# Odd layer: reordering of the pool-branch projections, the first partial output projection and the PSUM banks they use

A Trainium2 kernel in Tile, reviewed for correctness before it was run.

## The reference

~~~python
import math
import jax, jax.numpy as jnp
from jax import lax
import numpy as np
D_MODEL = 1024
BATCH = 1
SEQ = 512
DEPTH = 2
DEC_BATCH = 1
DEC_SEQ = 256
PAST_LEN = 128
N_EVEN = (DEPTH + 1) // 2
N_ODD = DEPTH // 2
HY_WIDTH = D_MODEL // 2
HY_SHORT = 3
HY_EMB = 33
HY_BANDS = (HY_EMB - 1) // 2
HY_FILT = 64
HY_INNER = 2
HY_MAX_DECAY = math.log(1e-2) / 0.3
HY_MIN_DECAY = math.log(1e-2) / 1.5
MLA_HEADS = 8
MLA_NOPE = 64
MLA_ROPE = 32
MLA_V = 64
MLA_Q_RANK = 384
MLA_KV_RANK = 256
ROPE_THETA = 10000.0
Q_BLOCK = 128
EVEN_IN = 3 * HY_WIDTH + MLA_Q_RANK + MLA_KV_RANK + MLA_ROPE
EVEN_MIX = HY_WIDTH + MLA_HEADS * MLA_V
CF_WIDTH = D_MODEL // 2
CF_KERNEL = 31
POOL_WIDTH = D_MODEL // 2
POOL_WINDOWS = (2, 4, 8, 16)
POOL_GROUP = POOL_WIDTH // len(POOL_WINDOWS)
ODD_IN = 2 * CF_WIDTH + POOL_WIDTH
ODD_MIX = CF_WIDTH + POOL_WIDTH
D_FF = 4 * D_MODEL
DN_ALPHA = (2 * DEPTH) ** 0.25
DN_BETA = (8 * DEPTH) ** -0.25
LN_EPS = 1e-5
RMS_EPS = 1e-6
kernel_name = 'hyena_mla_conformer_pool_deepnorm_encoder'
def layer_norm(x, g, b):
    xf = x.astype(jnp.float32)
    mu = jnp.mean(xf, axis=-1, keepdims=True)
    var = jnp.mean(jnp.square(xf - mu), axis=-1, keepdims=True)
    return ((xf - mu) * lax.rsqrt(var + LN_EPS) * g + b).astype(x.dtype)
def rms_norm(x, g):
    xf = x.astype(jnp.float32)
    return (xf * lax.rsqrt(jnp.mean(jnp.square(xf), axis=-1, keepdims=True) + RMS_EPS) * g).astype(x.dtype)
def depthwise_conv(x, w, b):
    k, c = w.shape
    y = lax.conv_general_dilated(x, w.reshape(k, 1, c).astype(x.dtype), window_strides=(1,),
                                 padding=[(k // 2, k // 2)],
                                 dimension_numbers=('NWC', 'WIO', 'NWC'),
                                 feature_group_count=c)
    return y + b
def rope_tables(L):
    inv = 1.0 / (ROPE_THETA ** (jnp.arange(0, MLA_ROPE, 2, dtype=jnp.float32) / MLA_ROPE))
    ang = jnp.arange(L, dtype=jnp.float32)[:, None] * inv[None, :]
    return jnp.cos(ang), jnp.sin(ang)
def apply_rope(x, cos, sin):
    x1, x2 = jnp.split(x, 2, axis=-1)
    cos = cos.astype(x.dtype)
    sin = sin.astype(x.dtype)
    return jnp.concatenate([x1 * cos - x2 * sin, x2 * cos + x1 * sin], axis=-1)
def hyena_filter(L, w1, b1, w_inner, b_inner, freq, w_out):
    f32 = jnp.float32
    t = jnp.linspace(0.0, 1.0, L, dtype=f32)[:, None]
    ang = 2.0 * math.pi * jnp.arange(L, dtype=f32)[:, None] / L
    bands = jnp.linspace(1e-4, HY_BANDS - 1, HY_BANDS, dtype=f32)[None, :]
    feats = jnp.concatenate([t, jnp.cos(bands * ang), -jnp.sin(bands * ang)], axis=-1)
    h = jnp.sin(freq * (feats @ w1 + b1))
    for i in range(HY_INNER):
        h = jnp.sin(freq * (h @ w_inner[i] + b_inner[i]))
    k = (h @ w_out).astype(f32)
    deltas = jnp.abs(jnp.linspace(HY_MIN_DECAY, HY_MAX_DECAY, HY_WIDTH, dtype=f32))
    decay = jnp.exp(-t * deltas)
    h_f = k[:, :HY_WIDTH] * decay
    h_b = k[:, HY_WIDTH:] * decay
    return jnp.concatenate([h_f, jnp.zeros((1, HY_WIDTH), f32), h_b[:0:-1]], axis=0)
def hyena_mix(u, conv_w, conv_b, w1, b1, w_inner, b_inner, freq, w_out, skip):
    L = u.shape[1]
    uc = depthwise_conv(u, conv_w, conv_b)
    x0, x1, v = jnp.split(uc, 3, axis=-1)
    z = (x1 * v).astype(jnp.float32)
    g = hyena_filter(L, w1, b1, w_inner, b_inner, freq, w_out)
    n = 2 * L
    zf = jnp.fft.rfft(z, n=n, axis=1)
    gf = jnp.fft.rfft(g, n=n, axis=0)
    y = jnp.fft.irfft(zf * gf[None], n=n, axis=1)[:, :L]
    y = y + z * skip
    return x0 * y.astype(x0.dtype)
def mla_mix(p, q_norm, w_uq, kv_norm, w_ukv):
    B, L, _ = p.shape
    cq, ckv, k_rope = jnp.split(p, [MLA_Q_RANK, MLA_Q_RANK + MLA_KV_RANK], axis=-1)
    q = (rms_norm(cq, q_norm) @ w_uq).reshape(B, L, MLA_HEADS, MLA_NOPE + MLA_ROPE)
    kv = (rms_norm(ckv, kv_norm) @ w_ukv).reshape(B, L, MLA_HEADS, MLA_NOPE + MLA_V)
    q_nope, q_rope = q[..., :MLA_NOPE], q[..., MLA_NOPE:]
    k_nope, v = kv[..., :MLA_NOPE], kv[..., MLA_NOPE:]
    cos, sin = rope_tables(L)
    q_rope = apply_rope(q_rope, cos[:, None, :], sin[:, None, :])
    k_rope = apply_rope(k_rope, cos, sin)
    scale = (MLA_NOPE + MLA_ROPE) ** -0.5
    nb = L // Q_BLOCK
    def to_blocks(a):
        return jnp.moveaxis(a.reshape(B, nb, Q_BLOCK, *a.shape[2:]), 1, 0)
    def attend(qs):
        qn, qr = qs
        s = (jnp.einsum('bqhd,bkhd->bhqk', qn, k_nope).astype(jnp.float32)
             + jnp.einsum('bqhr,bkr->bhqk', qr, k_rope).astype(jnp.float32))
        pr = jax.nn.softmax(s * scale, axis=-1)
        return jnp.einsum('bhqk,bkhd->bqhd', pr.astype(v.dtype), v)
    o = lax.map(attend, (to_blocks(q_nope), to_blocks(q_rope)))
    return jnp.moveaxis(o, 0, 1).reshape(B, L, MLA_HEADS * MLA_V)
def conformer_mix(u, dw_w, dw_b, ln_g, ln_b):
    a, gate = jnp.split(u, 2, axis=-1)
    h = a * jax.nn.sigmoid(gate)
    h = depthwise_conv(h, dw_w, dw_b)
    h = layer_norm(h, ln_g, ln_b)
    return jax.nn.silu(h)
def pool_mix(u, pool_w, pool_scale):
    B, L, _ = u.shape
    uf = u.astype(jnp.float32)
    cs = jnp.concatenate([jnp.zeros((B, 1, POOL_WIDTH), jnp.float32), jnp.cumsum(uf, axis=1)], axis=1)
    pos = jnp.arange(L)
    outs = []
    for gi, w in enumerate(POOL_WINDOWS):
        lo = w // 2
        hi = w - 1 - lo
        start = jnp.clip(pos - lo, 0, L)
        end = jnp.clip(pos + hi + 1, 0, L)
        sl = slice(gi * POOL_GROUP, (gi + 1) * POOL_GROUP)
        c = cs[..., sl]
        mean = (jnp.take(c, end, axis=1) - jnp.take(c, start, axis=1)) / (end - start).astype(jnp.float32)[None, :, None]
        d = (mean - uf[..., sl]).astype(u.dtype)
        outs.append(d @ pool_w[gi])
    return jnp.concatenate(outs, axis=-1) * pool_scale
def even_mixer(x, w, i):
    p = x @ w['ev_w_in'][i]
    hy = hyena_mix(p[..., :3 * HY_WIDTH], w['hy_conv_w'][i], w['hy_conv_b'][i],
                   w['hy_filt_w1'][i], w['hy_filt_b1'][i], w['hy_filt_w_inner'][i],
                   w['hy_filt_b_inner'][i], w['hy_filt_freq'][i], w['hy_filt_w_out'][i],
                   w['hy_skip'][i])
    at = mla_mix(p[..., 3 * HY_WIDTH:], w['mla_q_norm'][i], w['mla_w_uq'][i],
                 w['mla_kv_norm'][i], w['mla_w_ukv'][i])
    return jnp.concatenate([hy, at], axis=-1) @ w['ev_w_out'][i]
def odd_mixer(x, w, i):
    p = x @ w['od_w_in'][i] + w['od_b_in'][i]
    cf = conformer_mix(p[..., :2 * CF_WIDTH], w['cf_dw_w'][i], w['cf_dw_b'][i],
                       w['cf_ln_g'][i], w['cf_ln_b'][i])
    pl = pool_mix(p[..., 2 * CF_WIDTH:], w['pool_w'][i], w['pool_scale'][i])
    return jnp.concatenate([cf, pl], axis=-1) @ w['od_w_out'][i] + w['od_b_out'][i]
def trunk(x, w):
    for layer in range(DEPTH):
        i = layer // 2
        if layer % 2 == 0:
            mix = even_mixer(x, w, i)
        else:
            mix = odd_mixer(x, w, i)
        x = layer_norm(DN_ALPHA * x + mix, w['ln1_g'][layer], w['ln1_b'][layer])
        h = jnp.square(jax.nn.relu(x @ w['mlp_w1'][layer])) @ w['mlp_w2'][layer]
        x = layer_norm(DN_ALPHA * x + h, w['ln2_g'][layer], w['ln2_b'][layer])
    return x
def setup_inputs(seed: int = 0) -> dict:
    key = jax.random.key(seed)
    ks = iter(jax.random.split(key, 64))
    def nrm(shape, scale):
        return scale * jax.random.normal(next(ks), shape, jnp.float32)
    def gain(shape):
        return 1.0 + nrm(shape, 0.01)
    return {
        'x_prompt': nrm((BATCH, SEQ, D_MODEL), 1.0),
        'x_sample': nrm((DEC_BATCH, DEC_SEQ, D_MODEL), 1.0),
        'ev_w_in': nrm((N_EVEN, D_MODEL, EVEN_IN), D_MODEL ** -0.5),
        'hy_conv_w': nrm((N_EVEN, HY_SHORT, 3 * HY_WIDTH), HY_SHORT ** -0.5),
        'hy_conv_b': nrm((N_EVEN, 3 * HY_WIDTH), 0.01),
        'hy_filt_w1': nrm((N_EVEN, HY_EMB, HY_FILT), HY_EMB ** -0.5),
        'hy_filt_b1': nrm((N_EVEN, HY_FILT), 0.1),
        'hy_filt_w_inner': nrm((N_EVEN, HY_INNER, HY_FILT, HY_FILT), HY_FILT ** -0.5),
        'hy_filt_b_inner': nrm((N_EVEN, HY_INNER, HY_FILT), 0.1),
        'hy_filt_freq': 1.0 + nrm((N_EVEN, HY_FILT), 0.1),
        'hy_filt_w_out': nrm((N_EVEN, HY_FILT, 2 * HY_WIDTH), HY_FILT ** -0.5),
        'hy_skip': nrm((N_EVEN, HY_WIDTH), 1.0),
        'mla_q_norm': gain((N_EVEN, MLA_Q_RANK)),
        'mla_w_uq': nrm((N_EVEN, MLA_Q_RANK, MLA_HEADS * (MLA_NOPE + MLA_ROPE)), MLA_Q_RANK ** -0.5),
        'mla_kv_norm': gain((N_EVEN, MLA_KV_RANK)),
        'mla_w_ukv': nrm((N_EVEN, MLA_KV_RANK, MLA_HEADS * (MLA_NOPE + MLA_V)), MLA_KV_RANK ** -0.5),
        'ev_w_out': nrm((N_EVEN, EVEN_MIX, D_MODEL), EVEN_MIX ** -0.5 * DN_BETA),
        'od_w_in': nrm((N_ODD, D_MODEL, ODD_IN), D_MODEL ** -0.5),
        'od_b_in': nrm((N_ODD, ODD_IN), 0.01),
        'cf_dw_w': nrm((N_ODD, CF_KERNEL, CF_WIDTH), CF_KERNEL ** -0.5),
        'cf_dw_b': nrm((N_ODD, CF_WIDTH), 0.01),
        'cf_ln_g': gain((N_ODD, CF_WIDTH)),
        'cf_ln_b': nrm((N_ODD, CF_WIDTH), 0.01),
        'pool_w': nrm((N_ODD, len(POOL_WINDOWS), POOL_GROUP, POOL_GROUP), POOL_GROUP ** -0.5),
        'pool_scale': 1.0 + nrm((N_ODD, POOL_WIDTH), 0.1),
        'od_w_out': nrm((N_ODD, ODD_MIX, D_MODEL), ODD_MIX ** -0.5 * DN_BETA),
        'od_b_out': nrm((N_ODD, D_MODEL), 0.01),
        'ln1_g': gain((DEPTH, D_MODEL)),
        'ln1_b': nrm((DEPTH, D_MODEL), 0.01),
        'mlp_w1': nrm((DEPTH, D_MODEL, D_FF), D_MODEL ** -0.5),
        'mlp_w2': nrm((DEPTH, D_FF, D_MODEL), D_FF ** -0.5 * DN_BETA),
        'ln2_g': gain((DEPTH, D_MODEL)),
        'ln2_b': nrm((DEPTH, D_MODEL), 0.01),
    }
def reference(x_prompt, x_sample, ev_w_in, hy_conv_w, hy_conv_b, hy_filt_w1, hy_filt_b1,
              hy_filt_w_inner, hy_filt_b_inner, hy_filt_freq, hy_filt_w_out, hy_skip,
              mla_q_norm, mla_w_uq, mla_kv_norm, mla_w_ukv, ev_w_out,
              od_w_in, od_b_in, cf_dw_w, cf_dw_b, cf_ln_g, cf_ln_b, pool_w, pool_scale,
              od_w_out, od_b_out, ln1_g, ln1_b, mlp_w1, mlp_w2, ln2_g, ln2_b):
    w = {
        'ev_w_in': ev_w_in, 'hy_conv_w': hy_conv_w, 'hy_conv_b': hy_conv_b,
        'hy_filt_w1': hy_filt_w1, 'hy_filt_b1': hy_filt_b1,
        'hy_filt_w_inner': hy_filt_w_inner, 'hy_filt_b_inner': hy_filt_b_inner,
        'hy_filt_freq': hy_filt_freq, 'hy_filt_w_out': hy_filt_w_out, 'hy_skip': hy_skip,
        'mla_q_norm': mla_q_norm, 'mla_w_uq': mla_w_uq, 'mla_kv_norm': mla_kv_norm,
        'mla_w_ukv': mla_w_ukv, 'ev_w_out': ev_w_out,
        'od_w_in': od_w_in, 'od_b_in': od_b_in, 'cf_dw_w': cf_dw_w, 'cf_dw_b': cf_dw_b,
        'cf_ln_g': cf_ln_g, 'cf_ln_b': cf_ln_b, 'pool_w': pool_w, 'pool_scale': pool_scale,
        'od_w_out': od_w_out, 'od_b_out': od_b_out,
        'ln1_g': ln1_g, 'ln1_b': ln1_b, 'mlp_w1': mlp_w1, 'mlp_w2': mlp_w2,
        'ln2_g': ln2_g, 'ln2_b': ln2_b,
    }
    y_prompt = trunk(x_prompt, w)
    y_sample = trunk(x_sample, w)
    return (y_prompt, y_sample)
_first_inputs = setup_inputs
def setup_inputs(seed=0):
    import zlib
    import numpy as np
    out = dict(_first_inputs(seed))
    spreads = {}
    factors = {'hy_conv_b': 4.596,
     'mla_q_norm': 8.0,
     'mla_kv_norm': 8.0,
     'od_b_in': 52.069,
     'cf_dw_b': 44.621,
     'cf_ln_g': 64.0,
     'cf_ln_b': 64.0,
     'pool_scale': 2.688,
     'od_b_out': 34.659,
     'ln1_g': 12.715,
     'ln1_b': 12.757,
     'ln2_g': 15.451,
     'ln2_b': 15.36}
    for name, (base, spread) in spreads.items():
        noise = np.random.default_rng([zlib.crc32(name.encode()), seed]).standard_normal(out[name].shape)
        drawn = base * np.exp(spread * noise) if base else spread * noise
        out[name] = __import__('jax').numpy.asarray(drawn.astype(out[name].dtype))
    for name, factor in factors.items():
        out[name] = (out[name] * factor).astype(out[name].dtype)
    return out
_narrow_inputs = setup_inputs
def setup_inputs(seed=0):
    out = dict(_narrow_inputs(seed))
    wider = {'cf_ln_g': 10.9,
     'cf_ln_b': 10.01,
     'od_b_out': 4.69,
     'ln1_g': 3.12,
     'ln2_g': 3.61,
     'ln2_b': 3.58}
    for name, times in wider.items():
        mean = out[name].mean()
        out[name] = (mean + times * (out[name] - mean)).astype(out[name].dtype)
    return out
_drawn_inputs = setup_inputs
def setup_inputs(seed=0):
    import zlib
    import numpy as np
    out = dict(_drawn_inputs(seed))
    spreads = {}
    factors = {}
    for name, (base, spread) in spreads.items():
        noise = np.random.default_rng([zlib.crc32(name.encode()), seed]).standard_normal(out[name].shape)
        drawn = base * np.exp(spread * noise) if base else spread * noise
        out[name] = __import__('jax').numpy.asarray(drawn.astype(out[name].dtype))
    for name, factor in factors.items():
        out[name] = (out[name] * factor).astype(out[name].dtype)
    return out
~~~

## The kernel before

This version passed the check below.

Parts that the change does not touch are left out, as marked.

~~~python
import math
from contextlib import ExitStack
import numpy as np
import concourse.bass as bass
import concourse.tile as tile
from concourse import mybir
from concourse.masks import make_identity
F32 = mybir.dt.float32
F32R = mybir.dt.float32r
AF = mybir.ActivationFunctionType
ALU = mybir.AluOpType
AX = mybir.AxisListType
P = 128
D = 1024
KD = D // P
LP, LS = 512, 256
T = LP + LS
NT = T // P
SEQS = ((0, LP), (LP, LS))
FF = 4096
ALPHA = float(4.0 ** 0.25)
LN_EPS = 1e-5
RMS_EPS = 1e-6
QSCALE = float(96 ** -0.5)
CK = 31
PADC = CK // 2
WINS = (2, 4, 8, 16)
TWO_PI = 2.0 * math.pi
RC1 = 6.28125
RC2 = float(np.float32(TWO_PI - RC1))
RMAGIC = 12582912.0
LAG = 3
FOI = 1
AHEAD = 4
NZ = 16
MU = '12'
MS = 'dddd'
RB = 5
SB = 1
SQB = 3
FT = 'hhhhhdhdhhhdhhdhhdhhhhhd'
WM = 'pddddd'
WH = 'ddppdpddppdd'
GC = '000000100000'
QW = 'pd'
YL = 'ddddpddpdddd'
PM = 'dpdpdpdpdpdpdpdpdpdpdpppdpdpdpdpdpdp'
ZL = "dddddd"
S1 = "sv fn fa ck cq"
S2 = "x0 tp zc0 zc1"
NV = ((20, 20, 22, 23), (23, 23, 23, 23))
NA = ((40, 40, 40, 40), (40, 40, 40, 40))
GRP = ((0, 384), (384, 384))
C_CW, C_CB, C_QN, C_KN, C_FI = 0, 36, 48, 51, 53
C_BI, C_DW, C_DB, C_CG, C_CBB, C_PS = 57, 69, 193, 197, 201, 205
NCOL = 209
# ... lines 57 to 123 left out
def _layout(i):
# ... lines 125 to 150 left out
    out["w_pool"] = g["pool_w"][0].transpose(1, 0, 2).reshape(P, 512)
    out["w_oo"] = _moving_units(g["od_w_out"][0])
    for l in range(2):
        out[f"w1_{l}"] = _feature_units(g["mlp_w1"][l])
# ... lines 155 to 181 left out
class _Encoder:
# ... lines 183 to 186 left out
    def pool(self, name, bufs=1, side=None, space=None, reuse="tile"):
# ... lines 188 to 194 left out
        return self.tc.tile_pool(name=name, bufs=bufs, **kw)
    def t(self, pool, shape, tag, dt=F32, bufs=None):
        self.n += 1
        kw = {} if bufs is None else {"bufs": bufs}
        return pool.tile(shape, dt, tag=tag, name=f"{tag}_{self.n}", **kw)
    def bank(self, use):
        tags = use if self.paired else {"a": "as", "b": "bo"}.get(use, use)
        return self.t(self.psum, [P, 512], tags[self.turn(use) % len(tags)], bufs=2)
    def bank2(self, tag):
        return self.t(self.psum, [P, 512], tag, bufs=2)
    def turn(self, use):
# ... lines 206 to 209 left out
            self.nc.scalar.activation(dst, src, AF.Copy)
        elif eng == "pool":
            self.nc.gpsimd.tensor_copy(dst, src)
        else:
            self.nc.vector.tensor_copy(dst, src)
    def lo(self, dst, src, hi, eng="dve"):
        e = self.nc.vector if eng == "dve" else self.nc.gpsimd
        e.tensor_tensor(out=dst, in0=src, in1=hi.bitcast(F32), op=ALU.subtract)
    def split(self, h, l, src, he="act", le="dve"):
        self.hi(h, src, he)
        self.lo(l, src, h, le)
    def ring(self):
        self.nw += 1
        return self.rings[self.nw % len(self.rings)]
    def raw(self, pool):
        return self.t(pool, [P, 1024], "raw", bufs=self.nraw[pool])
    def weights(self, src, n=1024, le="dve", soon=True):
        with self.tc.high_priority() if soon else ExitStack():
            pool = self.ring()
            raw = self.raw(pool)
            self.nc.sync.dma_start(raw[:, :n], src)
            h = self.t(pool, [P, 1024], "wh", F32R)
            l = self.t(pool, [P, 1024], "wl", F32R)
            self.split(h[:, :n], l[:, :n], raw[:, :n], le=le)
        return h, l
    def presplit(self, name, src):
        v = self.t(self.dr, [2, P, 1024], "ps")
        for q, w in enumerate(self.weights(src, soon=False)):
            self.nc.sync.dma_start(v[q], w.bitcast(F32))
        self.ready[name] = v
    def load_ready(self, name):
        with self.tc.high_priority():
            pool = self.ring()
            w = [self.t(pool, [P, 1024], g, F32R) for g in ("wh", "wl")]
            for q, v in enumerate(w):
                self.nc.sync.dma_start(v.bitcast(F32), self.ready[name][q])
        return w
    def mm3(self, out, a, b, start, stop):
        mm = self.nc.tensor.matmul
        mm(out, a[0], b[0], start=start, stop=False)
        mm(out, a[0], b[1], start=False, stop=False)
        mm(out, a[1], b[0], start=False, stop=stop)
    def col(self, c):
        c -= self.col0
        return self.cols[:, c : c + 1]
    def load_cols(self, pool, a, b):
        self.col0 = a
        self.cols = self.t(pool, [P, b - a], "cols")
        self.nc.sync.dma_start(self.cols, self.d["cols"][:, a:b])
    def feature_tile(self, out, wu, x, off, n):
        wh, wl = (w.rearrange("p (k m) -> p k m", k=KD) for w in wu)
        for k in range(KD):
            xs = [q[:, k % 4, off : off + n] for q in x[k // 4]]
            self.mm3(out, (wh[:, k], wl[:, k]), xs, k == 0, k == KD - 1)
    def quads(self, pool, tag="quad"):
        return [
            tuple(self.t(pool, [P, 4, T], tag, F32R) for _ in range(2)) for _ in range(2)
        ]
    def run(self):
        tc = self.tc
        with self.pool("cp") as self.cp, self.pool("dr", space=bass.MemoryType.DRAM) as self.dr:
            self.setup()
            tail = ExitStack()
            self.psum = tail.enter_context(self.pool("ps", space=bass.MemoryType.PSUM))
            self.turns, self.paired = {}, False
            ra = tail.enter_context(self.pool("ra", 2))
            self.rings, self.nraw[ra] = [ra], 2
            with self.pool("mx", 4, side="right") as mx:
                mix = self.even_mixer(mx)
                tok = tail.enter_context(self.pool("tok"))
                rb = tail.enter_context(self.pool("rb", 3))
                self.rings, self.nraw[rb], self.nw = [ra, ra, rb, rb, rb], 1, 4
                xs = ExitStack()
                xp = xs.enter_context(self.pool("xp", 4))
                self.acc = [self.t(tok, [P, D], f"acc{t}") for t in range(NT)]
                with self.pool("l1") as lp:
                    x = self.out_proj_even(mix, xp, lp)
            d = self.d
            later = [(("w_oi", i), d["w_oi"][i]) for i in range(12)]
            later += [(("w_oo", c, kp), d["w_oo"][c, kp]) for c in range(2) for kp in (2, 3, 0, 1)]
            self.ready = {}
            x = self.mlp(0, x, 2, xp, later)
            with ExitStack() as rs:
                with self.pool("o2") as o2:
                    odd = self.odd_mixer(x, xp, o2)
                    xp2 = rs.enter_context(self.pool("xp2", 4, side="right"))
                    with self.pool("l2") as lp:
                        x = self.out_proj_odd(odd, xp2, lp)
                xs.close()
                self.mlp(1, x, 6, None, [])
# ... lines 300 to 335 left out
    def stats(self, t, pool):
# ... lines 337 to 342 left out
        return mv
    def layer_norm(self, t, rows, pool, xq, bank):
        nc = self.nc
        acc, mv = self.acc[t], self.stats(t, pool)
# ... lines 347 to 368 left out
        for h in (1, 0):
            ps = self.bank(bank)
            for j in range(4):
                k = 4 * h + j
                nc.tensor.transpose(ps[:, j * P : j * P + P], acc[:, k * P : k * P + P], self.ident)
            src = ps.rearrange("p (j t) -> p j t", j=4)
            self.split(xq[h][0][:, :, t * P : t * P + P], xq[h][1][:, :, t * P : t * P + P], src)
    def proj_part(self, ps, mix, t, ws, kps, first, last):
        for i, kp in enumerate(kps):
            for j in range(2):
                k = 2 * kp + j
                a = [q[:, k % 4, t * P : t * P + P] for q in mix[k // 4]]
                b = [w[:, j * 512 : j * 512 + 512] for w in ws[kp]]
                self.mm3(ps, a, b, first and i + j == 0, last and i == len(kps) - 1 and j == 1)
    def proj_add(self, ps, t, c):
        av = self.acc[t][:, c * 512 : c * 512 + 512]
        self.nc.vector.scalar_tensor_tensor(out=av, in0=av, scalar=ALPHA, in1=ps, op0=ALU.mult, op1=ALU.add)
    def proj_weights(self, name, c, kps):
        if name == "w_oo":
            return {kp: self.load_ready((name, c, kp)) for kp in kps}
        return {kp: self.weights(self.d[name][c, kp]) for kp in kps}
    def out_proj_even(self, mix, xp, lp):
        self.site = 0
        nc = self.nc
        xq = self.quads(xp)
        for c in range(2):
            ws = self.proj_weights("w_eo", c, range(4))
            for t in range(NT):
                nc.sync.dma_start(self.acc[t][:, c * 512 : c * 512 + 512], self.d["xtok"][t][:, c * 512 : c * 512 + 512])
            if c == 1:
                rows = self.ln_rows(lp, 0)
            for t in range(NT):
                ps = self.bank("b")
                self.proj_part(ps, mix, t, ws, range(4), True, True)
                self.proj_add(ps, t, c)
                if c == 1 and t >= LAG:
                    self.layer_norm(t - LAG, rows, lp, xq, "b")
        for t in range(NT - LAG, NT):
            self.layer_norm(t, rows, lp, xq, "b")
        return xq
    def out_proj_odd(self, odd, xp, lp):
        self.site = 2
        mix, ws, norm = odd
        xq = self.quads(xp)
        rows = self.ln_rows(lp, 4)
        def full(t, c):
            ps = self.bank("ab")
            self.proj_part(ps, mix, t, ws, (2, 3, 0, 1), True, True)
            self.proj_add(ps, t, c)
        pss = [self.bank("ab") for t in range(4)]
        for t, ps in enumerate(pss):
            self.proj_part(ps, mix, t, ws, (3, 0, 1), True, False)
        for t, ps in enumerate(pss):
            self.proj_part(ps, mix, t, ws, (2,), False, True)
            self.proj_add(ps, t, 0)
        ws = self.proj_weights("w_oo", 1, (2, 3, 0, 1))
        for t in range(4):
            full(t, 1)
        norm(1)
        for i, (t, c) in enumerate(((4, 1), (5, 1), (4, 0), (5, 0))):
            if i == 2:
                ws = self.proj_weights("w_oo", 0, (2, 3, 0, 1))
            full(t, c)
            self.layer_norm(i, rows, lp, xq, "so")
        for t in (4, 5):
            self.layer_norm(t, rows, lp, xq, "so")
        return xq
    def mlp(self, l, x, row, xp, later):
        nc = self.nc
        w1, w2 = self.d[f"w1_{l}"], self.d[f"w2_{l}"]
        self.site = 1 + 2 * l
        H = T // 2
        add, sub = ALU.add, ALU.subtract
        with self.pool("ml") as mp:
            def raw_tile():
                return self.t(mp, [P, 1024], "mraw", bufs=RB)
            def up(ms):
                sq, wus = {}, {}
                for off, n in GRP:
                    for m in ms:
                        if m not in sq:
                            wus[m] = self.weights(w1[m])
                            sq[m] = self.t(mp, [P, T], "sq", bufs=SQB)
                        ps = self.bank2("a")
                        self.feature_tile(ps[:, :n], wus[m], x, off, n)
                        nc.scalar.activation(sq[m][:, off : off + n], ps[:, :n], AF.Relu)
                for m in ms:
                    nc.scalar.activation(sq[m], sq[m], AF.Square)
                return [sq[m] for m in ms]
            def halves(tag, src, n=T):
                v = [self.t(mp, [P, n], tag + q, F32R, bufs=2) for q in "hl"]
                self.split(*v, src)
                return [[q[:, i : i + H] for q in v] for i in range(0, n, H)]
# ... lines 462 to 476 left out
            def moving(e):
                def load(c, h):
                    with self.tc.high_priority():
                        v = raw_tile()
                        nc.sync.dma_start(v, w2[c, 2 * e + h])
                    return v
                def cut(v):
                    with self.tc.high_priority():
                        pool = self.ring()
                        w = [self.t(pool, [P, 1024], q, F32R) for q in ("wh", "wl")]
# ... lines 487 to 489 left out
                yield cut(b11)
                with self.tc.high_priority():
                    tt(b11, b12, b11, sub)
                    t2 = raw_tile()
                    tt(t2, b22, b11, sub)
                yield cut(t2)
                yield cut(b21)
                with self.tc.high_priority():
                    tt(b12, b22, b12, sub)
                yield cut(b12)
                yield cut(b11)
                with self.tc.high_priority():
                    tt(b21, b21, t2, sub)
                yield cut(b21)
# ... lines 504 to 507 left out
            def products(e, ops):
                w = moving(e)
                u = [self.t(mp, [P, 512], f"u{j}") for j in range(3)]
                def product(name):
                    b, pss = next(w), [self.bank2(g) for g in "sbo"]
                    for j, ps in enumerate(pss):
                        for kt in range(2):
                            self.mm3(
# ... lines 516 to 519 left out
                            )
                    return pss
                def into(r, c, pss, eng="dve"):
                    for j, v in enumerate(pss):
                        accumulate(3 * r + j, c, v, eng)
                def partial(pss):
                    for v, ps in zip(u, pss):
                        nc.vector.tensor_tensor(out=v, in0=v, in1=ps, op=ALU.add)
                if e == 0:
# ... lines 529 to 551 left out
                yield
                pss = product("S1")
                into(0, 1, pss)
                into(1, 1, pss)
                into(1, 0, product("A22"))
                yield
                into(0, 1, product("S4"))
                yield
            NE = FF // (4 * P)
# ... lines 561 to 584 left out
            e = NE - 1
            ws = [[self.weights(w2[c, 2 * e + j]) for j in range(2)] for c in range(2)]
            for t in range(NT):
                for c in range(2):
                    ps = self.bank("b")
                    for k in range(4):
                        a = [q[t // 3][:, t % 3 * P : t % 3 * P + P] for q in hid[4 * e + k]]
                        b = [w[:, (k % 2) * 512 : (k % 2) * 512 + 512] for w in ws[c][k // 2]]
                        self.mm3(ps, a, b, k == 0, k == 3)
                    accumulate(t, c, ps)
                self.layer_norm(t, rows, mp, xq, "a")
            return xq
    def even_mixer(self, mx):
        nc, d = self.nc, self.d
        x = self.quads(mx)
        self.spill = [self.t(self.dr, [P, 6, T], f"spill{q}") for q in "hl"]
        with self.pool("eb") as eb:
            self.h3 = self.t(eb, [P, T], "f3", F32R)
            for kt in range(3):
                for q in range(4):
                    self.t(eb, [P, 512], f"g{kt}{q}")
            with self.pool("s1") as sp:
                wu = self.weights(d["w_mla"][5])
                with self.tc.high_priority():
                    self.load_x(x, eb)
                self.mla_in(x, eb, sp, wu, self.filter_net(eb, sp))
            with self.pool("s2") as sp:
                for tag in S2.split():
                    if tag == "x0":
# ... lines 614 to 618 left out
                gates = self.hyena_in(x, eb, sp, self.filter_freq(eb, sp))
                mix = self.quads(mx)
                self.hyena_freq(eb, sp, mix[0], gates)
        with self.pool("at") as ap:
            self.paired = True
            self.attention(ap, mix[1])
            self.paired = False
        return mix
    def tmp(self, sp):
        return self.t(sp, [P, 512], "tp", bufs=5)
# ... lines 629 to 642 left out
    def filter_net(self, gp, sp):
# ... lines 644 to 653 left out
        for i in range(3):
            arg = self.t(sp, [P, T], "fa", bufs=2)
            for v, (off, n) in zip(h, SEQS):
                ps = self.bank("b")
                nc.tensor.matmul(ps[:, :n], fw[:, i], v, start=True, stop=True)
                nc.scalar.activation(arg[:, off : off + n], ps[:, :n], AF.Identity, bias=fb[:, i : i + 1], scale=freq)
            n = self.t(sp, [P, T], "fn", bufs=1)
# ... lines 661 to 693 left out
    def matrix(self, pool, s, e, src, sp):
        L = SEQS[s][1]
# ... lines 696 to 703 left out
    def filter_freq(self, gp, sp):
# ... lines 705 to 708 left out
        for s, (off, L) in enumerate(SEQS):
# ... lines 710 to 713 left out
            for e in range(2):
                for j in range(nj):
# ... lines 716 to 722 left out
                    for q in range(2):
                        ps = self.bank("b")
                        for c in range(2):
                            nc.tensor.matmul(ps, a, fo[q][c], start=c == 0, stop=c == 1)
# ... lines 727 to 746 left out
    def freq(self, s, kt, c_in, s_in, out, sp):
# ... lines 748 to 750 left out
        for f, src in ((0, c_in), (1, s_in)):
            pss = []
            for e in range(2):
                ps = self.bank("b")
                mh, ml = self.mats[s][e]
                for j in range(nj):
                    a = [m[:, f, j, kt * P : kt * P + P] for m in (mh, ml)]
                    self.mm3(ps, a, src[e, j], j == 0, j == nj - 1)
                pss.append(ps)
            odd = self.tmp(sp)
            nc.scalar.activation(odd, pss[1], AF.Copy)
            lo_, mi_ = out(2 * f), out(2 * f + 1)
            nc.vector.tensor_tensor(out=lo_, in0=pss[0], in1=odd, op=ALU.add)
            if f == 0:
                nc.vector.tensor_tensor(out=mi_, in0=pss[0], in1=odd, op=ALU.subtract)
            else:
                nc.vector.tensor_tensor(out=mi_, in0=odd, in1=pss[0], op=ALU.subtract)
            r += [lo_, mi_]
        return r
    def mla_in(self, x, eb, sp, wu, side):
# ... lines 771 to 780 left out
        def squares(ss, sq, first, last):
            with self.tc.high_priority():
                for ps, (off, n) in zip(ss, SEQS):
                    for q in range(2):
# ... lines 785 to 815 left out
        for off, n in SEQS:
            ps = self.bank("a")
            self.feature_tile(ps[:, :n], wu, x, off, n)
            nc.vector.tensor_tensor(out=kr[:, off : off + n], in0=ps[:, :n], in1=tab[off][:, :n], op=ALU.mult)
        self.split(kh, kl, kr)
        def rope_key():
            ko = [self.t(sp, [P, T], "sqh", F32R, bufs=2), self.t(sp, [P, T], "sql", F32R, bufs=2)]
            for off, n in SEQS:
                ps = self.bank("a")
                nc.tensor.matmul(ps[:, :n], sel, kh[:, off : off + n], start=True, stop=False)
                nc.tensor.matmul(ps[:, :n], sel, kl[:, off : off + n], start=False, stop=True)
                self.split(*(v[:, off : off + n] for v in ko), ps[:, :n])
            for q in range(2):
                nc.sync.dma_start(self.spill[q][:, 5], ko[q].bitcast(F32))
        for c0, i0, cnt, tag in groups:
            cf = [self.t(sp, [P, T], tag, bufs=cnt) for i in range(cnt)]
            ss = [self.bank("b") for _ in SEQS]
            for i in range(cnt):
                with self.tc.issue_after(self.ahead.ins) if i0 + i == 0 else ExitStack():
                    wu = self.weights(d["w_mla"][i0 + i], le="pool" if WM[i0 + i] == "p" else "dve")
                for off, n in SEQS:
                    ps = self.bank("a")
                    self.feature_tile(ps[:, :n], wu, x, off, n)
                    nc.scalar.activation(cf[i][:, off : off + n], ps[:, :n], AF.Copy)
# ... lines 840 to 856 left out
    def hyena_in(self, x, eb, sp, side):
# ... lines 858 to 860 left out
        def unit(m, dst):
            wu = self.weights(d["w_hy"][m], le="pool" if WH[m] == "p" else "dve")
            w = [self.col(C_CW + 12 * j + m) for j in range(3)]
            for s, (off, n) in enumerate(SEQS):
                ps = self.bank("a")
                self.feature_tile(ps[:, :n], wu, x, off, n)
                v = dst[s]
# ... lines 868 to 900 left out
        for s, (off, L) in enumerate(SEQS):
            zt = {}
            for e in range(2):
                for j in range(L // 256):
                    ps = self.bank("b")
                    for c in range(4):
                        src = z[c][s].rearrange("p (t e) -> p e t", e=2)[:, e, j * P : j * P + P]
# ... lines 908 to 913 left out
    def hyena_freq(self, gp, sp, mix, gates):
        nc, d = self.nc, self.d
        tt = lambda e, o, a, b, op: e.tensor_tensor(out=o, in0=a, in1=b, op=op)
        V, G_ = nc.vector, nc.gpsimd
        Y, first = [{}, {}], []
        for s, (off, L) in enumerate(SEQS):
            for kt in range(L // 256):
# ... lines 921 to 926 left out
                for a, b, g, q in ((zr, sr, gr, br), (zm, sm, gm, bm)):
                    p1 = self.tmp(sp)
                    p2 = self.tmp(sp)
                    E = [V if c == "d" else G_ for c in PM[12 * u + 6 * len(yy) :][:6]]
# ... lines 931 to 951 left out
        for s, (off, L) in enumerate(SEQS):
            h, nj = L // 2, L // 256
            inv = [first[s], self.mats[s][1]]
            pss = [self.bank("a") for c in range(4)]
            for e in range(2):
                for c, ps in enumerate(pss):
                    n = 0
                    for kt in range(nj):
                        for f in range(2):
# ... lines 961 to 963 left out
                            n += 1
            for c, ps in enumerate(pss):
                x0 = self.x0[c][:, off : off + L].rearrange("p (t e) -> p e t", e=2)
                V.tensor_tensor(out=x0, in0=x0, in1=ps[:, :L].rearrange("p (e t) -> p e t", e=2), op=ALU.mult)
                src = self.x0[c][:, off : off + L]
                self.split(mix[0][:, c, off : off + L], mix[1][:, c, off : off + L], src)
    def attention(self, ap, mix):
        nc, d = self.nc, self.d
        cn = [self.t(ap, [P, 5, T], f"cn{q}", F32R) for q in "hl"]
        K = [[[self.t(ap, [P, T], f"K{r}{i}{q}", F32R) for q in "hl"] for i in range(2)] for r in range(2)]
# ... lines 974 to 986 left out
        def prep(hd):
            p, o = hd // 2, hd % 2
            if o == 0:
                w[p] = self.weights(d["w_qk"][p], le="pool" if p or QW[0] == "p" else "dve")
                wk = [v[:, 768:].rearrange("p (k m) -> p k m", k=2) for v in w[p]]
                for off, n in SEQS:
                    ps = self.bank("a")
                    for k in range(2):
                        self.mm3(
# ... lines 996 to 1001 left out
            for off, n in SEQS:
                ps = self.bank("a")
                for k in range(3):
                    self.mm3(
# ... lines 1006 to 1010 left out
            for off, L in SEQS:
                for j in range(off // P, (off + L) // P):
                    ps = self.bank("s")
                    nc.tensor.matmul(
                        ps[:, :L], q[0][:, j * P : j * P + P], K[p % 2][o][0][:, off : off + L], start=True, stop=True
                    )
                    nc.vector.reduce_max(mx[:, j : j + 1], ps[:, :L], axis=AX.X)
# ... lines 1018 to 1027 left out
        V = [self.t(ap, [P, NT, 4, 192], f"V{q}", F32R) for q in range(2)]
        for t in range(NT):
            ps = self.bank("b")
            for k in range(2):
                a = [c[:, 3 + k, t * P : t * P + P] for c in cn]
# ... lines 1033 to 1041 left out
        for hd in range(8):
# ... lines 1043 to 1049 left out
            for off, L in SEQS:
                with self.tc.high_priority(200):
                    self.attend(ap, V, K[p % 2][o], q, dg, op, rs, p, o, off, L)
            if p < 3:
# ... lines 1054 to 1062 left out
            if o == 1:
                if p < 3:
                    nc.gpsimd.tensor_tensor(out=op, in0=op, in1=rb, op=ALU.mult)
                for off, L in ((0, T),) if p < 3 else SEQS:
                    o_, r_ = (v[:, off : off + L] for v in (op, rs))
                    if p == 3:
                        nc.vector.reciprocal(r_, r_)
                        nc.vector.tensor_tensor(out=o_, in0=o_, in1=r_, op=ALU.mult)
                    self.split(*(m[:, p, off : off + L] for m in mix), o_)
    def attend(self, ap, V, K, q, dg, op, rs, p, o, off, L):
        nc = self.nc
        t0 = off // P
        po = self.bank("o")
        for j in range(t0, t0 + L // P):
            ps = self.bank("b")
            a = [k[:, j * P : j * P + P] for k in K]
            nc.tensor.matmul(ps[:, :L], self.ones, dg[:, t0 : t0 + L // P], start=True, stop=False)
            self.mm3(ps[:, :L], a, [v[:, off : off + L] for v in q], False, True)
            ph = self.t(ap, [P, 512], "ph", F32R, bufs=2)
            pl = self.t(ap, [P, 512], "pl", F32R, bufs=2)
            nc.scalar.activation(ph[:, :L], ps[:, :L], AF.Exp, scale=QSCALE)
            nc.scalar.activation(ps[:, :L], ps[:, :L], AF.Exp, scale=QSCALE)
            self.lo(pl[:, :L], ps[:, :L], ph[:, :L])
            v = [w[:, j, p, 64 * o : 64 * o + P] for w in V]
            self.mm3(po[:, :L], v, (ph[:, :L], pl[:, :L]), j == t0, j == t0 + L // P - 1)
        a, b = (0, 64) if o == 0 else (64, 0)
        nc.scalar.activation(rs[a : a + 64, off : off + L], po[b : b + 64, :L], AF.Copy)
        nc.scalar.activation(op[a : a + 64, off : off + L], po[a : a + 64, :L], AF.Copy)
    def odd_mixer(self, x, xp, o2):
        nc, d = self.nc, self.d
        self.load_cols(o2, C_BI, NCOL)
        co = [[self.t(o2, [P, n], f"co{s}{j}") for s, (_, n) in enumerate(SEQS)] for j in range(4)]
        def norm(s):
            self.norm_stats(o2, [c[s] for c in co], s)(mix[0])
        with self.pool("od", side="right") as op:
            hp, df = [], []
            bo = self.t(op, [P, D], "bo")
            nc.sync.dma_start(bo, d["rows"][8:9, :].to_broadcast([P, D]))
            nc.scalar.activation(bo, bo, AF.Copy, scale=1.0 / ALPHA)
            for v in self.acc:
                nc.gpsimd.dma_start(v, bo, accum_op=ALU.add)
            for j in range(4):
                hp.append(self.conformer_tile(op, x, j))
                self.conv(op, co[j][0], hp[j][0], j, 0, self.bank2("o"))
            end = self.norm_stats(o2, [c[0] for c in co], 0)
            for g in (3, 2, 1, 0):
                v, sums = self.pool_in(op, x, g)
                df.insert(0, v)
                if g < 3:
                    self.pool_out(op, df[1], g + 1)
            self.pool_out(op, df[0], 0)
            mix = self.quads(xp)
            def put(gs, i):
                off, n = SEQS[i]
                for g in gs:
                    self.split(*(m[:, g, off : off + n] for m in mix[1]), df[g][i])
            put((3, 2), 0)
            end(mix[0])
            put((1, 0), 0)
            pair = [self.bank2("s") for _ in range(2)]
            with self.tc.issue_after(self.last.ins), self.tc.issue_after(sums.ins):
                for j in range(4):
                    self.conv(op, co[j][1], hp[j][1], j, 1, pair[j // 2][:, j % 2 * LS : j % 2 * LS + LS])
            put((3, 2, 1, 0), 1)
            ws = self.proj_weights("w_oo", 0, (3, 0, 1, 2))
        return mix, ws, norm
    def conformer_tile(self, op, x, j):
        nc, d = self.nc, self.d
        wa, wg = (self.load_ready(("w_oi", 2 * j + i)) for i in range(2))
        hps = []
        for i, (off, n) in enumerate(SEQS):
            hp = self.t(op, [P, n + 2 * PADC], f"hp{i}", bufs=(3, 4)[i])
            nc.gpsimd.memset(hp[:, :PADC], 0.0)
            nc.gpsimd.memset(hp[:, PADC + n :], 0.0)
            pa, pg = (self.bank("ab") for _ in range(2))
            self.feature_tile(pa[:, :n], wa, x, off, n)
            self.feature_tile(pg[:, :n], wg, x, off, n)
            sg = self.t(op, [P, 512], "sg", bufs=2)
            nc.scalar.activation(sg[:, :n], pg[:, :n], AF.Sigmoid, bias=self.col(C_BI + 2 * j + 1))
            nc.vector.scalar_tensor_tensor(
                out=hp[:, PADC : PADC + n], in0=pa[:, :n], scalar=self.col(C_BI + 2 * j), in1=sg[:, :n],
                op0=ALU.add, op1=ALU.mult,
            )
            hps.append(hp)
        return hps
    def conv(self, op, co, hp, j, s, acc):
        nc = self.nc
        n = SEQS[s][1]
        w = lambda k: self.col(C_DW + CK * j + k)
        nc.scalar.activation(acc, hp[:, :n], AF.Identity, scale=w(0), bias=self.col(C_DB + j))
        c2 = self.t(op, [P, n], f"c2{s}", bufs=(2, 3)[s])
        nv = NV[s][j]
        for k in range(nv, CK):
            if k == nv:
                nc.scalar.activation(c2, hp[:, k : k + n], AF.Copy, scale=w(k))
            else:
                c3 = self.t(op, [P, 512], "c3", bufs=2)[:, :n]
                nc.scalar.activation(c3, hp[:, k : k + n], AF.Copy, scale=w(k))
                nc.gpsimd.tensor_tensor(out=c2, in0=c2, in1=c3, op=ALU.add)
        for k in range(1, nv):
            v = acc if k < NA[s][j] else c2
            last = nc.vector.scalar_tensor_tensor(
                out=v, in0=hp[:, k : k + n], scalar=w(k), in1=v, op0=ALU.mult, op1=ALU.add
            )
        nc.vector.tensor_tensor(out=co, in0=acc, in1=c2, op=ALU.add)
        return last
    def norm_stats(self, op, co, s):
# ... lines 1170 to 1173 left out
        mv = self.t(op, [P, 16], "mv")[:, : 4 * nq]
        pss, nt, si = [self.bank2(g) for g in "osos"[:nq]], [], []
        for t, ps in enumerate(pss):
            for j in range(4):
                nc.tensor.transpose(ps[:, j * P : j * P + P], co[j][:, t * P : t * P + P], self.ident)
# ... lines 1179 to 1184 left out
        )
        for t, ps in enumerate(pss):
            v = self.t(op, [P, 512], "nv", bufs=4)
            nc.scalar.activation(v, ps, AF.Identity, bias=nb[:, t : t + 1], scale=mv[:, 2 * nq + t : 2 * nq + t + 1])
            nt.append(v)
        for j in range(4):
            ps = self.bank2("os"[j % 2])
            for t in range(nq):
                nc.tensor.transpose(ps[:, t * P : t * P + P], nt[t][:, j * P : j * P + P], self.ident)
            v = co[j]
            nc.scalar.activation(v, ps[:, :L], AF.Silu, scale=self.col(C_CG + j), bias=self.col(C_CBB + j))
            si.append(v)
        def end(mix):
            for j, v in enumerate(si):
                self.split(mix[0][:, j, off : off + L], mix[1][:, j, off : off + L], v)
        return end
    def pool_in(self, op, x, g):
        nc, d = self.nc, self.d
        PD = 8
        W = T + 3 * PD
        u = self.t(op, [P, W], "up", bufs=2)
        for a, b in ((0, PD), (PD + LP, 2 * PD + LP), (W - PD, W)):
            nc.gpsimd.memset(u[:, a:b], 0.0)
        wu = self.load_ready(("w_oi", 8 + g))
        if g == 3:
            self.edges = self.t(op, [P, 4, 2, 2, PD], "edges")
            nc.sync.dma_start(self.edges.rearrange("p g e s c -> p (g e s c)"), d["edges"].to_broadcast([P, 32 * 4]))
            self.psw = self.t(op, [P, 4], "psw")
            for i, w in enumerate(WINS):
                nc.vector.tensor_scalar(
                    out=self.psw[:, i : i + 1], in0=self.col(C_PS + i), scalar1=1.0 / w, scalar2=None, op0=ALU.mult
                )
        for i, (off, n) in enumerate(SEQS):
            ps = self.bank("ab")
            self.feature_tile(ps[:, :n], wu, x, off, n)
            o = off + PD * (1 + i)
            nc.scalar.activation(u[:, o : o + n], ps[:, :n], AF.Identity, bias=self.col(C_BI + 8 + g))
        df = self.t(op, [P, W], "df", bufs=4)
        inner = slice(PD, W - PD)
        nc.scalar.activation(df[:, inner], u[:, inner], AF.Copy, scale=float(WINS[g]))
        cur, lo, hi = u, 0, W
        sh = [(1, 0), (1, 1), (2, 2), (4, 4)]
        for lv in range(g + 1):
            a, b = sh[lv]
            nlo, nhi = lo + a, hi - b
            nx = self.t(op, [P, W], "ws", bufs=2)
            nc.gpsimd.tensor_tensor(
                out=nx[:, nlo:nhi], in0=cur[:, nlo - a : nhi - a], in1=cur[:, nlo + b : nhi + b], op=ALU.add
            )
            cur, lo, hi = nx, nlo, nhi
        for i, (off, n) in enumerate(SEQS):
            o = off + PD * (1 + i)
            for e, a in enumerate((o, o + n - PD)):
                v = cur[:, a : a + PD]
                nc.gpsimd.tensor_tensor(out=v, in0=v, in1=self.edges[:, g, e, i], op=ALU.mult)
        sums = nc.gpsimd.tensor_tensor(out=df[:, inner], in0=cur[:, inner], in1=df[:, inner], op=ALU.subtract)
        return [df[:, off + PD * (1 + i) : off + PD * (1 + i) + n] for i, (off, n) in enumerate(SEQS)], sums
    def pool_out(self, op, df, g):
        nc, d = self.nc, self.d
        if g == 3:
            self.wp = self.t(op, [P, 4, P], "wp")
            nc.sync.dma_start(self.wp.rearrange("p g m -> p (g m)"), d["w_pool"])
        for v, (off, n) in zip(df, SEQS):
            ps = self.bank("ab")
            nc.tensor.matmul(ps[:, :n], self.wp[:, g], v, start=True, stop=True)
            nc.scalar.activation(v, ps[:, :n], AF.Copy, scale=self.psw[:, g : g + 1])
def kernel(**inputs):
    import concourse.bacc as _bacc
    from concourse.bass_utils import run_bass_kernel_spmd as _run
    arrays = _layout(inputs)
    nc = _bacc.Bacc("TRN2", target_bir_lowering=False, num_devices=1)
    d = {
        k: nc.dram_tensor(f"in_{k}", a.shape, mybir.dt.from_np(a.dtype), kind="ExternalInput").ap()
        for k, a in arrays.items()
    }
    outs = []
    for name, n in (("y_prompt", LP), ("y_sample", LS)):
        o = nc.dram_tensor(name, (n, D), F32, kind="ExternalOutput").ap()
        outs += [o[t * P : t * P + P, :] for t in range(n // P)]
    with tile.TileContext(nc, schedule_with_timeline_sim=True) as tc:
        _Encoder(tc, d, outs).run()
    r = _run(nc, [{f"in_{k}": a for k, a in arrays.items()}], core_ids=[0])
    return tuple(r.results[0][n][None] for n in ("y_prompt", "y_sample"))
~~~

## The change

The change fills the tensor engine while the short sequence's depthwise convolution runs on the other engines. The partial output projection of the four prompt tiles, over the conformer rows and pool groups 3 and 2, moves from `out_proj_odd` into `odd_mixer`. Pool groups 1 and 0 are projected only afterwards. `pool_out` takes the "o" banks so that "a" and "b" can hold the four open sums, and `issue_after(self.mm.ins)` keeps the pool projections behind the larger matmul streams.

~~~diff
--- before.py
+++ after.py
@@ -247,9 +247,9 @@
     def mm3(self, out, a, b, start, stop):
         mm = self.nc.tensor.matmul
         mm(out, a[0], b[0], start=start, stop=False)
         mm(out, a[0], b[1], start=False, stop=False)
-        mm(out, a[1], b[0], start=False, stop=stop)
+        self.mm = mm(out, a[1], b[0], start=False, stop=stop)
     def col(self, c):
         c -= self.col0
         return self.cols[:, c : c + 1]
     def load_cols(self, pool, a, b):
@@ -407,18 +407,15 @@
             self.layer_norm(t, rows, lp, xq, "b")
         return xq
     def out_proj_odd(self, odd, xp, lp):
         self.site = 2
-        mix, ws, norm = odd
+        mix, ws, pss, norm = odd
         xq = self.quads(xp)
         rows = self.ln_rows(lp, 4)
         def full(t, c):
             ps = self.bank("ab")
             self.proj_part(ps, mix, t, ws, (2, 3, 0, 1), True, True)
             self.proj_add(ps, t, c)
-        pss = [self.bank("ab") for t in range(4)]
-        for t, ps in enumerate(pss):
-            self.proj_part(ps, mix, t, ws, (3, 0, 1), True, False)
         for t, ps in enumerate(pss):
             self.proj_part(ps, mix, t, ws, (2,), False, True)
             self.proj_add(ps, t, 0)
         ws = self.proj_weights("w_oo", 1, (2, 3, 0, 1))
@@ -1107,26 +1104,32 @@
             end = self.norm_stats(o2, [c[0] for c in co], 0)
             for g in (3, 2, 1, 0):
                 v, sums = self.pool_in(op, x, g)
                 df.insert(0, v)
-                if g < 3:
-                    self.pool_out(op, df[1], g + 1)
-            self.pool_out(op, df[0], 0)
+                if g < 2:
+                    with self.tc.issue_after(self.mm.ins):
+                        self.pool_out(op, df[2], g + 2)
             mix = self.quads(xp)
             def put(gs, i):
                 off, n = SEQS[i]
                 for g in gs:
                     self.split(*(m[:, g, off : off + n] for m in mix[1]), df[g][i])
             put((3, 2), 0)
             end(mix[0])
-            put((1, 0), 0)
             pair = [self.bank2("s") for _ in range(2)]
             with self.tc.issue_after(self.last.ins), self.tc.issue_after(sums.ins):
                 for j in range(4):
                     self.conv(op, co[j][1], hp[j][1], j, 1, pair[j // 2][:, j % 2 * LS : j % 2 * LS + LS])
+            ws = self.proj_weights("w_oo", 0, (3, 0, 1, 2))
+            pss = [self.bank("ab") for t in range(4)]
+            for t, ps in enumerate(pss):
+                self.proj_part(ps, mix, t, ws, (3, 0, 1), True, False)
+            with self.tc.issue_after(self.mm.ins):
+                for g in (1, 0):
+                    self.pool_out(op, df[g], g)
+            put((1, 0), 0)
             put((3, 2, 1, 0), 1)
-            ws = self.proj_weights("w_oo", 0, (3, 0, 1, 2))
-        return mix, ws, norm
+        return mix, ws, pss, norm
     def conformer_tile(self, op, x, j):
         nc, d = self.nc, self.d
         wa, wg = (self.load_ready(("w_oi", 2 * j + i)) for i in range(2))
         hps = []
@@ -1244,9 +1247,9 @@
         if g == 3:
             self.wp = self.t(op, [P, 4, P], "wp")
             nc.sync.dma_start(self.wp.rearrange("p g m -> p (g m)"), d["w_pool"])
         for v, (off, n) in zip(df, SEQS):
-            ps = self.bank("ab")
+            ps = self.bank2("o")
             nc.tensor.matmul(ps[:, :n], self.wp[:, g], v, start=True, stop=True)
             nc.scalar.activation(v, ps[:, :n], AF.Copy, scale=self.psw[:, g : g + 1])
 def kernel(**inputs):
     import concourse.bacc as _bacc
~~~

## The check

The check is the build for the chip, then a run in the instruction-level simulator with its race detector on. The run must end, and the outputs must be finite and agree with the reference within bounds. The ways it can end:

A. it passes
B. a data race: two accesses to the same memory (SBUF, PSUM or DRAM) that nothing orders, a PSUM bank conflict among them
C. a semaphore race: a wait that different increments can meet, or an increment or clear that is not ordered with a wait and can change what the wait sees
D. deadlock or hang: instructions wait on each other for ever, whether the build finds the cycle, the simulator stops, or the run times out
E. NaN or inf turns up in an output or on the way
F. wrong values: finite, but they differ from the reference by more than the check allows
G. a read of memory that was never written or still holds another tile's data, or an access out of bounds
H. the build refuses the kernel: no space, an operand or instruction that the hardware rules do not allow, or a check of the builder such as low-precision accumulation
I. the chip stops the program with an error

## The review, before the run

The arithmetic looks unchanged, so the risk is in order, slots and open accumulation groups.

**Group indices.** `df.insert(0, v)` prepends. At g=1 the list is [g1, g2, g3], so `pool_out(op, df[2], g + 2)` projects group 3. At g=0 it is [g0, g1, g2, g3], so `df[2]` is group 2. The later loop uses `df[g]` for 1 and 0. Each group is projected exactly once. Group 3 still comes first, so `self.wp` is loaded before any use, and `psw` is set in `pool_in` at g=3.

**Operands of the early partial.** `proj_part(..., (3, 0, 1), True, False)` reads k=6,7 (`mix[1]` slots 2,3) and k=0..3 (`mix[0]`), for tiles 0..3 only. `put((3, 2), 0)` and `end(mix[0])` write exactly those columns before it. The remaining kp=2 reads `mix[1]` slots 0,1. `put((1, 0), 0)` writes these before `out_proj_odd` runs. `put((3, 2, 1, 0), 1)` follows all four projections. Nothing is read unwritten.

**In-place `df`.** `pool_out` reads `v` by matmul, then overwrites `v` from PSUM; `put` reads it later. These are tracked read and write dependencies. "df" has `bufs=4` for four live groups, all inside the `od` pool.

**PSUM "a" and "b".** `bank("ab")` alternates the two tags, so four `pss` tiles take two slots of each, which is all of them. They stay open until `proj_add(ps, t, 0)`. No other "a" or "b" tile is requested in between, because `pool_out` moved to `bank2("o")`. With the old tag this would have been a slot cycle; it is closed. The eight removed turns are even, so parity does not move.

**PSUM "o" and "s".** The "o" order is four conv accumulators, four tiles of `norm_stats` for the prompt, four tiles of groups 3 and 2, four of groups 1 and 0, then `norm(1)`. With two slots, each waits only on earlier tiles whose readers are also earlier in the code. The two `pair` tiles fill "s" until the second convolution ends; the next "s" request is in `norm(1)`. There is no cycle.

**Accumulation groups.** The first product of kp=3 has `start=True`, and the final kp=2 pass has `start=False`. The Trainium skill's PSUM page says a starting matmul clears written-bits only over its own bank and quadrants. The interposed `pool_out` matmuls start in "o" banks, so they cannot clear the partial sums.

**Ordering edges.** `self.mm` is the third matmul of the latest `mm3`. In the loop it belongs to `pool_in`; after the partials it is the last product of t=3. Both precede the block that depends on them. The edges bind only tensor-engine instructions, so the `wp` DMA and the activations are free. The partials depend on `pool_in`, `norm_stats` and the weight loads, never on groups 1 and 0, so no edge points backwards.

**Weight ring.** `proj_weights("w_oo", 0, (3, 0, 1, 2))` is still the last ring request in `odd_mixer`, so slot order is unchanged. Four units fit in five slots. The next column's loads need kps 3, 0 and 1 released, which the partials do.

**Quads.** `mix` reuses the four slots of `x`. First writes remain `mix[1]` then `mix[0]`, after the last `pool_in` has read `x`.

**Interface.** The return and the unpacking both have four items. `pss` lives in the outer PSUM pool, so closing `od` does not release it.

**Numerics.** The same products are summed in the same kp order.

The place that deserves the least trust is the long hold of all "a" and "b" banks across the `issue_after` block, because any hidden request for those tags there would stop the build. The visible code has none.

Chances: A 92%, B 1%, C 1%, D 3%, E 0.5%, F 1%, G 0.5%, H 1%, I 0%.

Forecast: A

## The result

The version passed the check. It also gave the right result on a Trainium2 chip.

## Which parts matter

Each of these was run through the same check:

- the change without its part at lines 411 to 411 (from `mix, ws, norm = odd`) of the kernel before: was refused by the build ("ValueError: too many values to unpack (expected 3) /   line 1268, in kernel: _Encoder(tc, d, outs).run() /   line 297, in run: x = self.out_proj_odd(odd, xp2, lp)")

## Why

**Four open sums hold every "a" and "b" slot.** `pss = [self.bank("ab") for t in range(4)]` alternates the two tags. Four tiles therefore take both slots of "a" and both of "b". They are released only by `self.proj_add(ps, t, 0)` in `out_proj_odd`.

Between the two, the code shown requests no "a" or "b" tile. `pool_out` now says `ps = self.bank2("o")`, `norm_stats` uses "o" and "s", and the second convolution writes into `pair`, which is "s".

The small slip would be to keep `self.bank("ab")` in `pool_out`. In code order `pss` is first, the projections of groups 1 and 0 come second, and `proj_add` is last. The first of those projections would wait for a slot held by `pss`. Its release needs the kp=2 products, which read what `put((1, 0), 0)` copies from those same projections. That is a slot cycle (not run).

**The "o" queue moves forward.** In code order "o" serves four convolution accumulators, four `norm_stats` tiles, four tiles for groups 3 and 2, four for groups 1 and 0, then three in `norm(1)`. Each tile's last reader is traced before the tile that needs its slot two places later.

**The partial sums keep their written-bits.** The first product over kp=3 starts the sum, the pass over (3, 0, 1) ends with `last` False, and kp=2 continues with `first` False. The pool projections now traced in between start sums only in "o" banks. The Trainium skill's page "PSUM — Partial Sum Buffer" limits a starting matmul's clearing to its own bank and quadrants. On a chip, by that page, a start in a held bank would lose a partial sum without any error (not run).

**Operands exist when the partial reads them.** `put((3, 2), 0)` and `end(mix[0])` are traced before the partial and write the columns of tiles 0 to 3. kp=2 reads `mix[1]` slots 0 and 1, filled later by `put((1, 0), 0)` and before `out_proj_odd`.

**Group indices match.** After `df.insert(0, v)`, trip g=1 has [g1, g2, g3] and trip g=0 has [g0, g1, g2, g3]. So `self.pool_out(op, df[2], g + 2)` projects group 3, then group 2. Leaving `df[1]` there would apply one group's weights to another's data, in place (not run).

**The added edges point backwards in code order.** In the loop, `self.mm` is the last product of the `pool_in` just traced. After the partials it is the last product of tile 3. Neither needs the projection placed behind it.

**Interface.** The return has four items, and so has `mix, ws, pss, norm = odd`. With that line left as it was, the build stopped with "ValueError: too many values to unpack (expected 3)". `self.psum` belongs to `tail`, so `pss` outlives the "od" pool.

**Not settled.** The passing run shows that everything holds together. The one partial run decides only the unpacking. No run isolates the bank move, the `issue_after` edges or the later place of the projections, and no timing is shown. `ln_rows` is left out above, so whether it requests an "a" or "b" bank cannot be read here; the pass shows that nothing in it closes a cycle.

## On a chip

A simulator pass alone would leave open whether the chip behaves the same where it checks nothing itself: by the PSUM page of the Trainium skill, a cleared written-bit gives wrong numbers and no error. The result states that this version also gave the right result on a Trainium2 chip, which closes that for the run made. Nothing shown says how much time the new order saves.

## The review in hindsight

The review forecast A, and that was right. The deciding step was the slot count: "four `pss` tiles take two slots of each, which is all of them", followed by the check that `pool_out` had moved to `bank2("o")`. It then named the cycle that the old tag would have made, and counted the "o" queue instead of assuming that it had room.

It was also right to single out the long hold of "a" and "b" as the least certain place, since `ln_rows` cannot be read above. Its reason, that any hidden request there would stop the build, is too strong: a request whose work the release does not need, directly or through other waits, would wait for the slot and then go on.

One sentence is incomplete: "The partials depend on `pool_in`, `norm_stats` and the weight loads". They also depend on the projections of groups 3 and 2, because `put((3, 2), 0)` copies `df` after `pool_out` has overwritten it. Those projections are traced earlier, and what they wait on (their `df`, `wp`, `psw`, an earlier `pool_in` product and "o" slots) is traced earlier still, so the conclusion stands.

The remark that parity does not move is true but not needed. Any four consecutive turns over two alternating tags take two of each.

## What to carry to other kernels

When an accumulation is started earlier so that it stays open across other work, list every PSUM tile requested between its start and its release, and check that none shares its tag once the slots are full. Then check whether the release needs that other work, because together the two make a cycle. On trn2, also check that no matmul in between starts a sum in the same bank and quadrant, since that clears the open sum's written-bits silently. When a function's return gains a value, change the caller's unpacking with it.
